# A change to a kernel

A Trainium2 kernel in Tile. Each change is traced through the code before it is run; then its result is given, and at the end why.

## The inputs

From the reference program:

~~~python
D_MODEL = 1024
BATCH = 1
SEQ = 1024
DEPTH = 1
DEC_BATCH = 8
DEC_SEQ = 4
PAST_LEN = 8192
PAGE_SIZE = 128
D_LRU = D_MODEL // 2
LRU_BLOCKS = 8
LRU_BW = D_LRU // LRU_BLOCKS
CONV_W = 4
LRU_C = 8.0
D_RWKV = D_MODEL - D_LRU
RWKV_HEAD = 64
RWKV_HEADS = D_RWKV // RWKV_HEAD
R_DECAY = 64
R_ICLR = 64
R_GATE = 128
D_MIX = D_LRU + D_RWKV
RWKV_PROJ_W = 3 * D_RWKV + R_DECAY + R_ICLR + R_GATE
IN_W = 2 * D_LRU + RWKV_PROJ_W
D_FF = 256 * ((8 * D_MODEL // 3 + 255) // 256)
N_MOD = 9
NORM_EPS = 1e-6
GN_EPS = 64e-5
L2_EPS = 1e-12
kernel_name = "hybrid_rglru_rwkv7_adaln_step"
~~~

The reference program's inputs, by name, type and shape:

~~~text
x_prompt: float32 [1, 1024, 1024]
x_sample: float32 [8, 4, 1024]
c_prompt: float32 [1, 1024]
c_sample: float32 [8, 1024]
state_lru_conv: float32 [1, 8, 3, 512]
state_lru_h: float32 [1, 8, 512]
state_rwkv_shift: float32 [1, 8, 1792]
state_rwkv_wkv: float32 [1, 8, 8, 64, 64]
w_ada: float32 [1, 1024, 9216]
b_ada: float32 [1, 9216]
ffn1_norm: float32 [1, 1024]
ffn1_w_gate: float32 [1, 1024, 2816]
ffn1_w_up: float32 [1, 1024, 2816]
ffn1_w_down: float32 [1, 2816, 1024]
mix_norm: float32 [1, 1024]
w_in: float32 [1, 1024, 2816]
w_out: float32 [1, 1024, 1024]
lru_conv_w: float32 [1, 4, 512]
lru_conv_b: float32 [1, 512]
lru_wx: float32 [1, 8, 64, 64]
lru_bx: float32 [1, 512]
lru_wa: float32 [1, 8, 64, 64]
lru_ba: float32 [1, 512]
lru_lambda: float32 [1, 512]
rwkv_mu: float32 [1, 1792]
rwkv_w0: float32 [1, 512]
rwkv_w2: float32 [1, 64, 512]
rwkv_a0: float32 [1, 512]
rwkv_a2: float32 [1, 64, 512]
rwkv_g2: float32 [1, 128, 512]
rwkv_k_k: float32 [1, 512]
rwkv_k_a: float32 [1, 512]
rwkv_r_k: float32 [1, 8, 64]
rwkv_ln_w: float32 [1, 512]
rwkv_ln_b: float32 [1, 512]
ffn2_norm: float32 [1, 1024]
ffn2_w_gate: float32 [1, 1024, 2816]
ffn2_w_up: float32 [1, 1024, 2816]
ffn2_w_down: float32 [1, 2816, 1024]
final_norm: float32 [1024]
~~~

## The kernel

This version passes the check below. Parts that the changes do not touch are left out, as marked.

~~~python
import numpy as np
from contextlib import ExitStack
import concourse.bass as bass
import concourse.tile as tile
from concourse import mybir
F32 = mybir.dt.float32
F32R = mybir.dt.float32r
AF = mybir.ActivationFunctionType
ALU = mybir.AluOpType
PSUM = bass.MemoryType.PSUM
D, NP, NB, TS = 1024, 1024, 8, 4
T = NP + NB * TS
KD = D // 128
DFF = 2816
NH = DFF // 128
CH = [(0, 384), (384, 384), (768, 288)]
PL = NP - 768
NORM_EPS = 1e-6
GROUPS = [(0, 3), (3, 4)] + [(g, g + 3) for g in range(4, 22, 3)]
DL = 0.6065306597126334
CL = 64
NC = NP // CL
GN_EPS = 64e-5
L2_EPS = 1e-12
V_N1, V_NM, V_N2, V_NF = 72, 80, 88, 96
V_CW, V_CB, V_BX, V_BA, V_LAM = 104, 120, 124, 128, 132
V_MU, V_W0, V_A0, V_KK, V_KA, V_RK, V_LNW, V_LNB = 136, 150, 154, 158, 162, 166, 170, 174
def trunk(tc, a):
    nc = tc.nc
    es = ExitStack()
    const = es.enter_context(tc.tile_pool(name="const", bufs=1, reuse_waits="tile"))
    PL_, m = {}, {}
    def split(raw, hi, lo):
        nc.scalar.activation(hi, raw, AF.Copy)
        nc.vector.tensor_tensor(lo, raw, hi.bitcast(F32), op=ALU.subtract)
    def weight(src):
        r = PL_["w"].tile([128, 1024], F32, "wr", "wr")
        nc.sync.dma_start(r if len(src.shape) == 2 else r.rearrange("p (k o) -> p k o", k=src.shape[1]), src)
        h = PL_["w"].tile([128, 1024], F32R, "wh", "wh")
        l = PL_["w"].tile([128, 1024], F32R, "wl", "wl")
        split(r, h, l)
        return h, l
    def mm3(ps, parts):
        n = len(parts)
        for i, (wh, wl, xh, xl) in enumerate(parts):
            nc.tensor.matmul(ps, wh, xl, start=(i == 0), stop=False)
            nc.tensor.matmul(ps, wl, xh, start=False, stop=False)
            nc.tensor.matmul(ps, wh, xh, start=False, stop=(i == n - 1))
    class Pool:
        def __init__(self, pool, bufs):
            self.pool, self.bufs = pool, bufs
        def tile(self, shape, dt, tag, name):
            return self.pool.tile(shape, dt, tag=tag, name=name, bufs=self.bufs[tag])
    def opened(ph, name, bufs, **kw):
        return Pool(ph.enter_context(tc.tile_pool(name=name, bufs=1, **kw, reuse_waits="tile")), bufs)
    P = opened(es, "ps", {"mm": 3, "q": 2, "wu": 2, "py": 1}, space=PSUM)
    fn = [0]
    def F(shape, name):
        fn[0] += 1
        return P.tile(shape, F32, tag=("mm", "q", "wu", "mm", "q", "wu", "mm")[fn[0] % 7], name=name)
    def MM(shape, name):
        return P.tile(shape, F32, tag="mm", name=name)
    def PY(shape, name):
        return P.tile(shape, F32, tag="py", name=name)
    vec = const.tile([128, 178], F32, name="vec")
    nc.sync.dma_start(vec, a["vec"])
    cT = const.tile([128, KD, 32], F32, name="cT")
    nc.vector.memset(cT, 0.0)
    ctr = const.tile([128, KD, 9], F32, name="ctr")
    nc.sync.dma_start(ctr, a["cT"])
    nc.scalar.activation(cT[:, :, 0:9], ctr, AF.Silu)
    ones = const.tile([128, 1], F32, name="ones")
    nc.vector.memset(ones, 1.0 / D)
    ident = const.tile([128, 128], F32, name="ident")
    from concourse.masks import make_identity
    make_identity(nc, ident)
    eps = const.tile([128, 1], F32, name="eps")
    nc.vector.memset(eps, NORM_EPS)
    hp = es.enter_context(tc.tile_pool(name="hp", bufs=1, reuse_waits="tile"))
    PL_["mc"] = es.enter_context(tc.tile_pool(name="mc", bufs=1, side="right", reuse_waits="tile"))
    mod = const.tile([128, 72, 9], F32, name="mod")
    E = const.tile([128, 9], F32, name="E")
# ... lines 83 to 85 left out
    def ada(b, ps_, sp):
        t0, st = (b, KD) if b < KD else (2 * b, 1)
        ps = ps_([128, 256], "adaps")
        for hf in range(2):
            w = PL_["w"].tile([128, 1024], F32, "wr", "wa").rearrange("p (q o) -> p q o", q=4)
# ... lines 91 to 96 left out
        r = sp.tile([128, 256], F32, tag="adar", name="adar")
# ... lines 98 to 104 left out
    def coeff(s, i, k, gcol):
        nc.vector.scalar_tensor_tensor(s[:, k, :], mod[:, 8 * i + k, :], 1.0,
                                       vec[:, gcol + k:gcol + k + 1].to_broadcast([128, 9]), op0=ALU.add, op1=ALU.mult)
    def rstd_of(ci, ps_, sp):
        c, n = CH[ci]
        b = n // 4
        acc = sp.tile([128, n], F32, tag="acc", name="nacc")
        for k in range(KD):
            if k == 0:
                nc.scalar.activation(acc, x[:, 0, c:c + n], AF.Square)
            else:
                sq = sp.tile([128, n], F32, tag="sq", name="nsq")
# ... lines 117 to 121 left out
        rn = sp.tile([128, 4], F32, tag="rn", name="rn")
# ... lines 123 to 127 left out
        rs = sp.tile([128, n], F32, tag="rs", name="nrs")
        nc.scalar.activation(rs, pb, AF.Copy)
        return rs
    def norm(k, ci, rs, sc, i_sh, h, sp):
        c, n = CH[ci]
        np_ = n if ci < 2 else PL
        t = sp.tile([128, n], F32, tag="t", name="nt")
        sh = mod[:, 8 * i_sh + k, :]
        nc.vector.scalar_tensor_tensor(t[:, 0:np_], x[:, k, c:c + np_], sc[:, k, 0:1], rs[:, 0:np_],
                                       op0=ALU.mult, op1=ALU.mult)
        hi, lo = h[ci][0][:, k, 0:np_], h[ci][1][:, k, 0:np_]
        nc.scalar.activation(hi, t[:, 0:np_], AF.Identity, bias=sh[:, 0:1])
        nc.vector.scalar_tensor_tensor(lo, t[:, 0:np_], sh[:, 0:1], hi.bitcast(F32), op0=ALU.add, op1=ALU.subtract)
    def norm_samples(rs, sc, i_sh, h, sp):
        t = sp.tile([128, KD, 32], F32, tag="t", name="nts")
        tk = t.rearrange("p k (b s) -> p k b s", b=NB)
        xs = x[:, :, NP:T]
        nc.vector.tensor_tensor(t, xs, rs[:, PL:PL + 32].unsqueeze(1).to_broadcast([128, KD, 32]), op=ALU.mult)
        nc.vector.tensor_tensor(tk, tk, sc[:, :, 1:9].unsqueeze(3).to_broadcast([128, KD, NB, TS]), op=ALU.mult)
        nc.vector.tensor_tensor(tk, tk, mod[:, 8 * i_sh:8 * i_sh + 8, 1:9].unsqueeze(3).to_broadcast([128, KD, NB, TS]), op=ALU.add)
        split(t, h[2][0][:, :, PL:PL + 32], h[2][1][:, :, PL:PL + 32])
    def acc_x(ps, ci, ob, g, gs):
        c, n = CH[ci]
        np_ = n if ci < 2 else PL
        nc.vector.scalar_tensor_tensor(x[:, ob, c:c + np_], ps[:, 0:np_], g[:, ob, 0:1], x[:, ob, c:c + np_],
                                       op0=ALU.mult, op1=ALU.add)
        if np_ < n:
            nc.vector.tensor_tensor(sacc[:, ob, :], ps[:, np_:n], sacc[:, ob, :], op=ALU.add)
    sacc = const.tile([128, KD, 32], F32, name="sacc")
    def add_samples(g):
        sv = sacc.rearrange("p k (b s) -> p k b s", b=NB)
        nc.vector.tensor_tensor(sv, sv, g[:, :, 1:9].unsqueeze(3).to_broadcast([128, KD, NB, TS]), op=ALU.mult)
        nc.vector.tensor_tensor(x[:, :, NP:T], x[:, :, NP:T], sacc, op=ALU.add)
    def ffn(pre, h, gc, sp, hid, done, bg=iter(())):
        nc.vector.memset(sacc, 0.0)
        for g0, g1 in GROUPS:
            ms = list(range(g0, g1))
            hid_t = []
            for m in ms:
# ... lines 167 to 170 left out
                fh = hid.tile([128, T], F32R, tag="fh", name="fh")
                fl = hid.tile([128, T], F32R, tag="fl", name="fl")
                hid_t.append((fh, fl))
                for ci, (c, n) in enumerate(CH):
# ... lines 175 to 179 left out
                    sg = sp.tile([128, n], F32, tag="t", name="sg")
                    nc.scalar.activation(sg, pg, AF.Silu)
                    hf = sp.tile([128, n], F32, tag="t", name="hf")
# ... lines 183 to 199 left out
    dram = es.enter_context(tc.tile_pool(name="dram", bufs=1, space=bass.MemoryType.DRAM))
    RW = 2304
    dC = [dram.tile([NP, RW], F32, name=f"dc{h}") for h in range(2)]
    MN = (256, 0)
    OV = (0, 2048)
    O2, OT, OG = 1024, 1536, 1792
    dKs = dram.tile([2, 2, 32, 2, 192], F32, name="dks")
    dM = dram.tile([4, NC, 128, 64], F32, name="dm")
    dGs = dram.tile([2, 2, 32, 2, 128], F32, name="dgs")
    dAs = dram.tile([128, 4, 2, 32], F32, name="das")
    dBV = dram.tile([2, 64, 2, 2, T], F32, name="dbv")
    dY = dram.tile([4, 128, T], F32, name="dy")
    dT1 = dram.tile([4, NC, 2, 32, 32], F32, name="dt1")
    def rows(h, off, n):
        return dC[h][:, off:off + n].rearrange("(c s) f -> s c f", s=CL)
    def smp(ap, w=TS):
        return ap.rearrange("p (b s) -> p b s", s=w)
    def chk(ap, w=CL):
        return ap.rearrange("p (c s) -> p c s", s=w)
    def mixer_consts():
        m = {}
        g2 = PL_['mc'].tile([128, 512], F32, name="g2w")
        nc.sync.dma_start(g2, a["g2"])
        m["g2"] = g2
        for n, sh in (("cmask", [128, 128]), ("smask", [32, 64]), ("bmask", [128, NB]), ("shiftT", [128, 14, NB]),
                      ("convT", [128, 4, NB, 3]), ("h0T", [128, 4, NB])):
            m[n] = PL_['mc'].tile(sh, F32, name=n)
            nc.sync.dma_start(m[n], a[n])
        bo = PL_['mc'].tile([128, 128], F32, name="bo")
# ... lines 229 to 232 left out
        hv = PL_['mc'].tile([128, 178], F32, name="hv")
        nc.vector.tensor_scalar(hv, vec, 0.5, None, op0=ALU.mult)
        m["hv"] = hv
        om = PL_['mc'].tile([128, 14], F32, name="om")
        nc.vector.tensor_scalar(om, vec[:, V_MU:V_MU + 14], -1.0, 1.0, op0=ALU.mult, op1=ALU.add)
        m["om"] = om
        oka = PL_['mc'].tile([128, 4], F32, name="oka")
        nc.vector.tensor_scalar(oka, hv[:, V_KA:V_KA + 4], -1.0, 1.0, op0=ALU.mult, op1=ALU.add)
        m["oka"] = oka
        m["shO"] = PL_['mc'].tile([128, 14, 9], F32, name="shO")
        m["cvO"] = PL_['mc'].tile([128, 4, 9, 3], F32, name="cvO")
        m["hO"] = PL_['mc'].tile([128, 4, 9], F32, name="hO")
        m["pc"] = PL_['mc'].tile([128, NC, 4], F32, name="pc")
        m["pcs"] = PL_['mc'].tile([128, 4, NB], F32, name="pcs")
        e2 = PL_['mc'].tile([128, 1], F32, name="gneps")
# ... lines 248 to 250 left out
        t = [PL_['mc'].tile([128, 4], F32, name=f"spt{i}") for i in range(5)]
# ... lines 252 to 264 left out
        m["sp4"] = PL_['mc'].tile([128, 4], F32, name="sp4")
        m["nsp8"] = PL_['mc'].tile([128, 4], F32, name="nsp8")
# ... lines 267 to 269 left out
        for n in ("lru_wx", "lru_wa"):
            w = PL_['mc'].tile([128, 4, 128], F32, name=n)
# ... lines 272 to 277 left out
    def proj(*tis):
        W = [weight(a["w_in"][ti]) for ti in tis]
        for ci, (c, n) in enumerate(CH):
            for j, w in enumerate(W):
                ps = MM([128, n], "pj") if len(W) == 1 else F([128, n], "pj")
                mm3(ps, [(w[0][:, 128 * k:128 * k + 128], w[1][:, 128 * k:128 * k + 128],
                          h2[ci][0][:, k], h2[ci][1][:, k]) for k in range(KD)])
                yield (ci, c, n, ps) if len(W) == 1 else (j, ci, c, n, ps)
    def evac_pad(R, pad, ps, ci, c, n):
        w = pad + TS
        o_ = pad + NP
        if ci < 2:
            nc.scalar.activation(R[:, pad + c:pad + c + n], ps, AF.Copy)
        else:
            nc.scalar.activation(R[:, pad + c:pad + NP], ps[:, 0:PL], AF.Copy)
            nc.scalar.activation(smp(R[:, o_:o_ + NB * w], w)[:, :, pad:w], smp(ps[:, PL:n]), AF.Copy)
    class Shifted:
        def __init__(self, mi):
            self.mi = mi
            self.xs = S("xs")
        def put(self, ci, c, n, ps):
# ... lines 299 to 306 left out
            if ci < 2:
                self.edge = PL_["sm_"].tile([128, 1], F32, tag="edge", name="edge", bufs=4)
# ... lines 309 to 315 left out
        def end(self):
            return self.xs
    def shifted(mi, wi):
        s = Shifted(mi)
        for p in proj(wi):
            s.put(*p)
        return s.end()
    qn = [0]
    def Q(shape, name):
        qn[0] += 1
        return P.tile(shape, F32, tag=("q", "wu")[qn[0] % 2], name=name)
    def gram(src, X, incl, swap):
        for c0 in range(0, NC, 8):
            pg = Q([128, 8, CL], "pgm")
            for c in range(8):
                t0 = CL * (c0 + c)
                for par in range(2):
                    v, o = slice(64 * par, 64 * par + 64), 64 * (par ^ swap)
                    nc.tensor.matmul(pg[o:o + 64, c], src[v, t0:t0 + CL], X[v, t0:t0 + CL], start=True, stop=True,
                                     tile_position=(64 * par, o))
            gm = PL_['sm_'].tile([128, 8, CL], F32, tag="gm", name="gm")
            nc.vector.tensor_tensor(gm, pg, m["cmask"][:, 64 * incl:64 * incl + 64].unsqueeze(1).to_broadcast([128, 8, CL]), op=ALU.mult)
            yield c0, gm
    def state_side(hp_, j, X):
        for h in range(2):
            nc.gpsimd.dma_start(rows(h, MN[h] + 128 * (4 * h + hp_) + 64 * j, CL), chk(X[64 * h:64 * h + 64, 0:NP]))
    def value_side(hp_, j, c0, gm):
        for h in range(2):
            nc.gpsimd.dma_start(rows(h, MN[h] + 128 * (4 * (1 - h) + hp_) + 64 * j, CL)[:, c0:c0 + 8], gm[64 * h:64 * h + 64])
    def prep_k(hp_, wa, k_=None):
# ... lines 346 to 348 left out
        for ci, (c, n) in enumerate(CH):
# ... lines 350 to 362 left out
        nc.vector.tensor_copy(m["pc"][:, :, hp_:hp_ + 1], Pp[:, :, CL:CL + 1])
# ... lines 364 to 366 left out
        st = Q([128, 9, 2], "st")
        rn = PL_['sm_'].tile([128, 9, 2], F32, tag="rn", name="rn")
# ... lines 369 to 387 left out
        A = S("A")
# ... lines 389 to 396 left out
        D_ = nc.gpsimd.dma_start
# ... lines 398 to 405 left out
    def grams_s(hp_, j, kt, bt, X):
        pg = [Q([32, 2, 32], "pgs") for par in range(2)]
        for kb, src in ((0, kt), (1, bt)):
            for par in range(2):
                v = slice(64 * par, 64 * par + 64)
                nc.tensor.matmul(pg[par][:, kb], src[v, NP:T], X[v, NP:T], start=True, stop=True, tile_position=(64 * par, 0))
        for par in range(2):
            gm = PL_['sm_'].tile([32, 2, 32], F32, tag="gms", name="gms")
            nc.vector.tensor_tensor(gm, pg[par], m["smask"][:, 32 * j:32 * j + 32].unsqueeze(1).to_broadcast([32, 2, 32]), op=ALU.mult)
            nc.gpsimd.dma_start(dGs[par, hp_ % 2, :, hp_ // 2].rearrange("s (k j t) -> s k j t", k=2, j=2)[:, :, j], gm)
    def prep_rv(hp_, kt, bt, Pp, Ps):
        col = lambda t, i: t[:, i + hp_:i + hp_ + 1]
        D_ = nc.gpsimd.dma_start
        r_ = shifted(hp_, 8 + hp_)
        nc.vector.tensor_tensor(chk(r_[:, 0:NP]), chk(r_[:, 0:NP]), Pp[:, :, 1:CL + 1], op=ALU.mult)
        nc.vector.tensor_tensor(smp(r_[:, NP:T]), smp(r_[:, NP:T]), Ps[:, :, 1:5], op=ALU.mult)
        state_side(hp_, 1, r_)
        D_(dAs[:, hp_, 1], r_[:, NP:T])
        bv = S("bv")
        nc.vector.tensor_tensor(bv, r_, kt, op=ALU.mult)
        rk = PL_['sm_'].tile([128, 128], F32, tag="rk", name="rk")
        nc.vector.tensor_scalar(rk, m["bo"], col(vec, V_RK), None, op0=ALU.mult)
        for c0, gm in gram(kt, r_, 1, 1):
            value_side(hp_, 1, c0, gm)
        for c0, gm in gram(bt, r_, 1, 0):
            for h in range(2):
                D_(rows(h, MN[h] + OG + 64 * hp_, CL)[:, c0:c0 + 8], gm[64 * h:64 * h + 64])
        grams_s(hp_, 1, kt, bt, r_)
        v_ = shifted(8 + hp_, 16 + hp_)
        for ci, (c, n) in enumerate(CH):
            ps = Q([128, n], "pbo")
            nc.tensor.matmul(ps, rk, bv[:, c:c + n], start=True, stop=True)
            nc.vector.tensor_tensor(bv[:, c:c + n], ps, v_[:, c:c + n], op=ALU.mult)
        for par in range(2):
            D_(dBV[hp_ % 2, :, hp_ // 2, par], bv[64 * par:64 * par + 64])
        for s in range(9):
            n = 128 if s < 8 else 32
            pt = Q([128, 3, 128], "ptr")
            for j, src in enumerate((kt, bt, v_)):
                nc.tensor.transpose(pt[0:n, j, :], src[:, 128 * s:128 * s + n], ident)
            if s % 2 == 0:
                kb = PL_['sm_'].tile([128, 2, 2, 3, 64], F32, tag="kbv", name="kbv", bufs=3)
            nc.scalar.activation(kb[0:n, s % 2].rearrange("p a j v -> p j a v"), pt[0:n].rearrange("p j (a v) -> p j a v", a=2), AF.Copy)
            if s == 8:
                nc.scalar.dma_start(dKs[:, hp_ % 2, :, hp_ // 2].rearrange("a t f -> t a f"), kb[0:32, 0].rearrange("p a j v -> p a (j v)"))
            elif s % 2:
                for par in range(2):
                    o2 = O2 + 64 * (4 * par + hp_)
                    for j, h, off in ((0, 1 - par, MN[1 - par] + o2), (1, par, MN[par] + o2), (2, 1 - par, OV[1 - par] + 64 * hp_)):
                        nc.scalar.dma_start(dC[h][128 * (s - 1):128 * (s + 1), off:off + 64].rearrange("(b r) f -> r b f", r=128), kb[:, :, par, j])
    def trow(par, g, s0, t0):
        off = MN[par] + OT + 64 * g + t0
        return dC[par][:, off:off + 32].rearrange("(c s) t -> c s t", s=CL)[:, s0:s0 + 32]
    def inverse(b):
        D_ = nc.gpsimd.dma_start
        M = PL_["iv"].tile([128, 32, 32], F32, tag="iM", name="iM")
        Tt = PL_["iv"].tile([128, 1024], F32, tag="iT", name="iT")
        tmp = PL_["iv"].tile([128, 1024], F32, tag="iX", name="iX")
# ... lines 464 to 466 left out
        for q, par, h, r0 in parts:
# ... lines 468 to 476 left out
        for q, par, h, r0 in parts:
# ... lines 478 to 482 left out
    def last_on(*engines):
        tr = nc.cur_bb.bb.instructions
        return [next(i for i in reversed(tr) if i.engine == e.engine) for e in engines]
    def merge(b, M, tmp):
        D_ = nc.gpsimd.dma_start
        st = ExitStack()
        for i in last_on(nc.tensor, nc.scalar, nc.sync):
            st.enter_context(tc.issue_after(i))
        mb = dM[2 * b:2 * b + 2].rearrange("g c s t -> (g c) s t")
        gc = slice(2 * b, 2 * b + 2)
        MA = M
        TX = tmp.rearrange("p (n t) -> p n t", t=32)
        for par in range(2):
            r0 = 64 * par
            nc.sync.dma_start(MA[r0:r0 + 32], mb[:, r0:r0 + 32, 32:64].rearrange("n s t -> s n t"))
            nc.sync.dma_start(TX[r0:r0 + 32], dT1[gc, :, par].rearrange("g c s t -> s (g c) t"))
            for g in range(2):
                nc.sync.dma_start(TX[r0 + 32:r0 + 64, NC * g:NC * g + NC], trow(par, 2 * b + g, 32, 32).rearrange("c s t -> s c t"))
        for half in range(2):
            pa = P.tile([128, NC, 32], F32, tag="py", name="pa")
            for n in range(NC):
                for par in range(2):
                    r0 = 64 * par
                    nc.tensor.matmul(pa[r0 + 32:r0 + 64, n, :], MA[r0:r0 + 32, NC * half + n, :], TX[r0:r0 + 32, NC * half + n, :],
                                     start=True, stop=True, tile_position=(r0, r0 + 32))
            for par in range(2):
                r0 = 64 * par + 32
                nc.scalar.activation(MA[r0:r0 + 32, NC * half:NC * half + NC], pa[r0:r0 + 32], AF.Copy)
        for half in range(2):
            pa = P.tile([128, NC, 32], F32, tag="py", name="pa")
            for n in range(NC):
                for par in range(2):
                    r0 = 64 * par
                    nc.tensor.matmul(pa[r0:r0 + 32, n, :], MA[r0 + 32:r0 + 64, NC * half + n, :], TX[r0 + 32:r0 + 64, NC * half + n, :],
                                     start=True, stop=True, tile_position=(r0 + 32, r0))
            for par in range(2):
                r0 = 64 * par
                nc.scalar.activation(TX[r0:r0 + 32, NC * half:NC * half + NC], pa[r0:r0 + 32], AF.Copy)
                D_(trow(par, 2 * b + half, 0, 32).rearrange("c s t -> s c t"), TX[r0:r0 + 32, NC * half:NC * half + NC])
        st.close()
    QS = [(q, q // 2, q % 2, slice(32 * q, 32 * q + 32)) for q in range(4)]
    def vterm(ps, gm, kb, stop):
        for g2 in range(2):
            for q, par, g1, qs in QS:
                nc.tensor.matmul(ps[qs, g2, :], gm[qs, g2, 0:32], kb[qs, g2, 128:192], start=(g2 == 0), stop=stop and g2 == 1,
                                 tile_position=(32 * q, 32 * q))
    def mterm(ps, gm, U):
        for g2 in range(2):
            for q, par, g1, qs in QS:
                nc.tensor.matmul(ps[qs, g2, :], gm[qs, g2, 64:96], U[qs, g2, :], start=True, stop=True, tile_position=(32 * q, 32 * q))
    def yterm(ps, gm, kb, U, j, start, stop):
        for g2 in range(2):
            for q, par, g1, qs in QS:
                nc.tensor.matmul(ps[qs, g2, :], gm[qs, g2, 32 + 64 * j:64 + 64 * j], kb[qs, g2, 128:192] if j == 0 else U[qs, g2, :],
                                 start=start and g2 == 0, stop=stop and g2 == 1, tile_position=(32 * q, 32 * q))
    def pairs(f):
        for g in range(4):
            for par in range(2):
                f(g, par, slice(64 * par, 64 * par + 64), g == 0)
    def chain():
        mm = nc.tensor.matmul
        def load(c):
            ch = PL_['rg'].tile([128, 2560], F32, tag="ch", name="ch")
            X2 = PL_['rg'].tile([128, 8, 64], F32, tag="X2", name="X2")
            for h in range(2):
                r = slice(64 * h, 64 * h + 64)
                nc.sync.dma_start(ch[r, 256 * h:256 * h + RW], dC[h][CL * c:CL * c + CL])
                nc.sync.dma_start(X2[r, 4 - 4 * h:8 - 4 * h].rearrange("p g v -> p (g v)"), dC[h][CL * c:CL * c + CL, OV[h]:OV[h] + 256])
            x1 = lambda par: ch[:, 0:256].rearrange("p (g v) -> p g v", g=4) if par else ch[:, 2304:2560].rearrange("p (g v) -> p g v", g=4)
            v4 = lambda o, n: ch[:, 256 + o:256 + o + n].rearrange("p (g t) -> p g t", t=64)
            return x1, X2, ch[:, 256:1280].rearrange("p (h j t) -> p h j t", h=8, j=2), v4(O2, 512), v4(OT, 256), v4(OG, 256)
        nxt = load(0)
        for par in range(2):
            nc.vector.memset(nxt[0](par)[64 * par:64 * par + 64], 0.0)
        for c in range(NC):
            x1, X2, L1, L2, tt, g2_ = nxt
            nxt = load(c + 1) if c + 1 < NC else None
            pcb = m["pc"][:, c, :].unsqueeze(2).to_broadcast([128, 4, 64])
            Sd = PL_['stp'].tile([128, 4, 64], F32, tag="Sd", name="Sd")
            for par in range(2):
                v = slice(64 * par, 64 * par + 64)
                nc.vector.tensor_tensor(Sd[v], x1(par)[v], pcb[v], op=ALU.mult)
            pw = P.tile([128, 4, 64], F32, tag="wu", name="pw")
            pairs(lambda g, par, v, st: mm(pw[v, g], L1[:, 4 * par + g, 0], x1(par)[:, g], start=True, stop=True, tile_position=(0, 64 * par)))
            W = PL_['stp'].tile([128, 4, 64], F32, tag="W", name="W")
            nc.scalar.activation(W, pw, AF.Copy)
            pu = P.tile([128, 4, 64], F32, tag="wu", name="pu")
            pairs(lambda g, par, v, st: mm(pu[v, g], tt[v, g], W[v, g], start=True, stop=True, tile_position=(64 * par, 64 * par)))
            nc.scalar.activation(X2[0:64, 0:4], pu[0:64], AF.Copy)
            nc.vector.tensor_copy(X2[64:128, 4:8], pu[64:128])
            pd = P.tile([128, 4, 64], F32, tag="wu", name="pd")
            pairs(lambda g, par, v, st: mm(pd[v, g], L2[:, 4 * par + g], X2[:, 4 * par + g], start=True, stop=True, tile_position=(0, 64 * par)))
            t = PL_['stp'].tile([128, 4, 64], F32, tag="t", name="St")
            nc.vector.tensor_tensor(t, pd, pcb, op=ALU.mult)
            if nxt:
                for par in range(2):
                    v = slice(64 * par, 64 * par + 64)
                    nc.vector.tensor_tensor(nxt[0](par)[v], t[v], Sd[v], op=ALU.add)
            else:
                nc.vector.tensor_tensor(t, t, Sd, op=ALU.add)
                nc.gpsimd.dma_start(a["p_wkv"], t)
            e = c % 2
            if e == 0:
                py = P.tile([128, 2, 4, 64], F32, tag="py", name="py")
            pairs(lambda g, par, v, st: mm(py[v, e, g], L1[:, 4 * par + g, 1], x1(par)[:, g], start=st and e == 0, stop=False, tile_position=(0, 64 * par)))
            pairs(lambda g, par, v, st: mm(py[v, e, g], g2_[v, g], X2[v, 4 * par + g], start=False, stop=(g == 3 and e == 1),
                                           tile_position=(64 * par, 64 * par)))
            if e:
                post(py.rearrange("p c a v -> p (c a) v"), CL * (c - 1))
    def group_norm(py, nh, o):
        tl = lambda n, sh: o(sh, F32, n)
        mu = tl("gmu", [128, nh])
        nc.vector.tensor_reduce(mu.unsqueeze(2), py, axis=mybir.AxisListType.X, op=ALU.add)
        nc.vector.tensor_scalar(mu, mu, 1.0 / 64, None, op0=ALU.mult)
        yc = tl("yc", [128, nh, 64])
        nc.vector.tensor_tensor(yc, py, mu.unsqueeze(2).to_broadcast([128, nh, 64]), op=ALU.subtract)
        sq = tl("ysq", [128, nh, 64])
        nc.scalar.activation(sq, yc, AF.Square)
        va = tl("gva", [128, nh])
        nc.vector.tensor_reduce(va.unsqueeze(2), sq, axis=mybir.AxisListType.X, op=ALU.add)
        nc.scalar.activation(va, va, AF.Sqrt, scale=1.0 / 64, bias=m["gneps"])
        nc.vector.reciprocal(va, va)
        nc.vector.tensor_tensor(yc, yc, va.unsqueeze(2).to_broadcast([128, nh, 64]), op=ALU.mult)
        return yc
    def gated(t0, w, src, o, tag):
        bv = o([128, 4, w], F32, "bvl")
        nc.gpsimd.dma_start(bv, dBV.rearrange("g v p a t -> (g v) (p a) t")[:, :, t0:t0 + w])
        o1 = o([128, 4, w], F32, "o1")
        for j in range(4):
# ... lines 612 to 615 left out
        pg = P.tile([128, 4, w], F32, tag=tag, name="pgt")
        for j in range(4):
            nc.tensor.matmul(pg[:, j], m["g2"][:, 128 * j:128 * j + 128], m["sgd"][:, t0:t0 + w], start=True, stop=True)
        for j in range(4):
            nc.vector.scalar_tensor_tensor(o1[:, j], o1[:, j], vec[:, V_LNB + j:V_LNB + j + 1], pg[:, j], op0=ALU.add, op1=ALU.mult)
        return o1
    def post(py, t0):
        o = lambda sh, dt, n: PL_["gn_"].tile(sh, dt, tag=n, name=n)
        yc = group_norm(py, 8, o)
        pt = P.tile([128, 2, 2, 2, CL], F32, tag="q", name="ptY")
        for c in range(2):
            for p in range(2):
                nc.tensor.transpose(pt[:, c, p].rearrange("p a t -> p (a t)"), yc[:, 4 * c + 2 * p:4 * c + 2 * p + 2].rearrange("p a b -> p (a b)"), ident)
        o1 = gated(t0, 2 * CL, lambda j: pt[:, :, j // 2, j % 2, :], o, "q")
        ci = t0 // 384
        hi, lo = m["y"][ci]
        c = t0 - CH[ci][0]
        split(o1, hi[:, 4:8, c:c + 2 * CL], lo[:, 4:8, c:c + 2 * CL])
    def post_s(py, o):
        yc = group_norm(py, 2, o)
        pt = P.tile([128, 128], F32, tag="mm", name="ptS")
        nc.tensor.transpose(pt, yc[:, 0:2].rearrange("p a b -> p (a b)"), ident)
        ys = o([128, 128], F32, "ys")
        nc.scalar.activation(ys, pt, AF.Copy)
        y2 = o([128, 4, 32], F32, "y2")
        for g2 in range(2):
            for g1 in range(2):
                for par in range(2):
                    q = 32 * (2 * par + g1)
                    nc.gpsimd.dma_start(y2[64 * g1:64 * g1 + 64, 2 * g2 + par], ys[64 * g2:64 * g2 + 64, q:q + 32])
        return gated(NP, 32, lambda j: y2[:, j].unsqueeze(1), o, "mm")
    def sample_rwkv():
        late = PL_["mc"].tile([128, 4, 32], F32, name="late")
        pa, pb = S("spa"), S("spb")
        lay = {"ar": (pa, 0, 256), "kb": (pa, 256, 384), "gm": (pa, 640, 256), "y2": (pa, 896, 128),
               "W0": (pb, 0, 128), "W1": (pb, 128, 128), "U0": (pb, 256, 128), "U1": (pb, 384, 128), "yc": (pb, 512, 128),
               "ysq": (pb, 640, 128), "bvl": (pb, 640, 128), "ys": (pb, 768, 128), "x2": (pb, 896, 64), "gmu": (pb, 960, 2), "gva": (pb, 962, 2)}
        def o(sh, dt, n):
            if n == "o1":
                return late
            t, c0, w = lay[n]
            r = t[:, c0:c0 + w]
            if len(sh) == 3:
                r = r.rearrange("p (a b) -> p a b", a=sh[1])
            if len(sh) == 4:
                r = r.rearrange("p (a b c) -> p a b c", a=sh[1], b=sh[2])
            return r
# ... lines 663 to 670 left out
        def from_state(j, ps_small):
            out = o([128, 2, 64], F32, f"W{j}")
            nc.vector.tensor_copy(out, ps_small)
            for g2 in range(2):
                ps = P.tile([128, NB, 64], F32, tag="mm", name="psS")
# ... lines 676 to 686 left out
        pw = P.tile([128, 2, 64], F32, tag="mm", name="pws")
        vterm(pw, gm, kb, True)
        W = from_state(0, pw)
        U = W
        for i in range(TS - 1):
            pu = P.tile([128, 2, 64], F32, tag="mm", name="pus")
            mterm(pu, gm, U)
            U = o([128, 2, 64], F32, f"U{i % 2}")
            nc.vector.tensor_tensor(U, pu, W, op=ALU.add)
        py = P.tile([128, 2, 64], F32, tag="mm", name="pys")
# ... lines 697 to 699 left out
        for g2 in range(2):
# ... lines 701 to 704 left out
            for l in range(2):
                g = 2 * g2 + l
                ps = P.tile([128, NB, 64], F32, tag="mm", name="psN")
# ... lines 708 to 717 left out
    def lru(f):
        col = lambda i: vec[:, i + f:i + f + 1]
        R = LR("R", 3 + NP + 56)
        Rs = smp(R[:, 3 + NP:3 + NP + 56], 7)
        nc.vector.memset(R[:, 0:3], 0.0)
        nc.vector.tensor_copy(Rs[:, :, 0:3], m["convT"][:, f])
        for ci, c, n, ps in proj(f):
            evac_pad(R, 3, ps, ci, c, n)
        nc.vector.tensor_copy(m["cvO"][:, f, 0, :], R[:, NP:NP + 3])
        nc.vector.tensor_copy(m["cvO"][:, f, 1:9, :], Rs[:, :, 4:7])
        xc = LR("xc")
        for j in (3, 0, 1, 2):
            w = vec[:, V_CW + 4 * j + f:V_CW + 4 * j + f + 1]
            for out, src in ((xc[:, 0:NP], R[:, j:j + NP]), (smp(xc[:, NP:T]), Rs[:, :, j:j + 4])):
                if j == 3:
                    nc.scalar.activation(out, src, AF.Identity, scale=w, bias=col(V_CB))
                else:
                    nc.vector.scalar_tensor_tensor(out, src, w, out, op0=ALU.mult, op1=ALU.add)
        gx, ga = LR("gx"), LR("ga")
        for ci, (c, n) in enumerate(CH):
            for w, dst, vb in ((m["wg"][0], gx, V_BX), (m["wg"][1], ga, V_BA)):
                ps = P.tile([128, n], F32, tag="mm", name="pgl")
                nc.tensor.matmul(ps, w[:, f, :], xc[:, c:c + n], start=True, stop=True)
                nc.scalar.activation(dst[:, c:c + n], ps, AF.Sigmoid, bias=col(vb))
        nc.vector.tensor_tensor(gx, gx, xc, op=ALU.mult)
        th = xc
        nc.scalar.activation(th, ga, AF.Tanh, scale=m["sp4"][:, f:f + 1])
        nc.scalar.activation(ga, ga, AF.Exp, scale=m["nsp8"][:, f:f + 1])
        nc.scalar.activation(th, th, AF.Sqrt)
        nc.vector.scalar_tensor_tensor(th, ga, 1.0, th, op0=ALU.add, op1=ALU.mult)
        nc.vector.tensor_tensor(gx, gx, th, op=ALU.mult)
        a0, b0 = smp(ga[:, NP:T])[:, :, 0:1], smp(gx[:, NP:T])[:, :, 0:1]
        t = PL_['sm_'].tile([128, NB, 1], F32, tag="lt", name="lt")
        nc.vector.tensor_tensor(t, a0, m["h0T"][:, f].unsqueeze(2), op=ALU.mult)
        nc.vector.tensor_tensor(b0, b0, t, op=ALU.add)
        nc.vector.memset(a0, 0.0)
        h = gx
        nc.vector.tensor_tensor_scan(h, ga, gx, 0.0, ALU.mult, ALU.add)
        nc.vector.tensor_copy(m["hO"][:, f, 0:1], h[:, NP - 1:NP])
        nc.vector.tensor_copy(m["hO"][:, f, 1:9].unsqueeze(2), smp(h[:, NP:T])[:, :, 3:4])
        ge = LR("ge")
        for ci, c, n, ps in proj(4 + f):
            nc.scalar.activation(ge[:, c:c + n], ps, AF.Gelu_apprx_tanh)
        nc.vector.tensor_tensor(ge, h, ge, op=ALU.mult)
        nc.gpsimd.dma_start(dY[f], ge)
    def w_out(done):
        for half in range(2):
            W = []
            for og in range(2):
                W.append([weight(a["w_out"][4 * half + 2 * j:4 * half + 2 * j + 2, :, 512 * og:512 * og + 512].rearrange("k p o -> p k o")) for j in range(2)])
                for ci, og_ in [(ci, og) for ci in range(3)] if half == 0 else [] if og == 0 else [(ci, g) for ci in range(3) for g in range(2)]:
                    c, n = CH[ci]
                    for o in range(4):
                        ps = MM([128, n], "po")
                        w = [(W[og_][k // 2], slice(512 * (k % 2) + 128 * o, 512 * (k % 2) + 128 * o + 128)) for k in range(4)]
                        mm3(ps, [(w[k][0][0][:, w[k][1]], w[k][0][1][:, w[k][1]],
                                  m["y"][ci][0][:, 4 * half + k], m["y"][ci][1][:, 4 * half + k]) for k in range(4)])
                        acc_x(ps, ci, 4 * og_ + o, g2c, None)
                    if half == 1 and og_ == 1:
                        if ci == 2:
                            add_samples(g2c)
                        done(ci)
    def h_tile(nm, ci):
        return tuple(hp.tile([128, KD, CH[ci][1]], F32R, tag=f"h{ci}{p}", name=f"h{ci}{p}{nm}") for p in "hl")
    def h_tiles(nm):
        return [h_tile(nm, ci) for ci in range(3)]
    def normed(nm, ps_, sp, sc, i_sh):
        h = []
        def done(ci):
            r = rstd_of(ci, ps_, sp)
            h.append(h_tile(nm, ci))
            for k in range(KD):
                norm(k, ci, r, sc, i_sh, h, sp)
            if ci == 2:
                norm_samples(r, sc, i_sh, h, sp)
        return h, done
    xT = a["xT"].rearrange("(k p) t -> p k t", p=128)
    sc1 = const.tile([128, KD, 9], F32, name="sc1")
    sc2 = const.tile([128, KD, 9], F32, name="sc2")
    sc3 = const.tile([128, KD, 9], F32, name="sc3")
    g1c = const.tile([128, KD, 9], F32, name="g1c")
    g3c = const.tile([128, KD, 9], F32, name="g3c")
    g2c = mod[:, 40:48, :]
    dX = dram.tile([128, KD, T], F32, name="dx")
    def ffn_pools(ph):
        hid = ph.enter_context(tc.tile_pool(name="hid", bufs=3, side="right", reuse_waits="tile"))
        sp = opened(ph, "sp", {"t": 3, "sq": 2, "acc": 1, "rs": 2, "adar": 1, "rn": 2}, side="right")
        return hid, sp
    with ExitStack() as ph:
        xp = ph.enter_context(tc.tile_pool(name="xp", bufs=1, reuse_waits="tile"))
        x = xp.tile([128, KD, T], F32, tag="x", name="x")
# ... lines 809 to 811 left out
        for ci, (c, n) in enumerate(CH):
# ... lines 813 to 835 left out
        h2, norm2 = normed("2", PY, sp, sc2, 3)
        def done(ci):
            norm2(ci)
            c, n = CH[ci]
            nc.sync.dma_start(dX[:, :, c:c + n], x[:, :, c:c + n])
        ffn("ffn1", h1, g1c, sp, hid, done, bg=bg)
        for _ in bg:
            pass
    with ExitStack() as ph:
        PL_["w"] = opened(ph, "w1", {"wr": 2, "wh": 2, "wl": 2}, side="right")
        ml = ph.enter_context(tc.tile_pool(name="ml", bufs=1, side="right", reuse_waits="tile"))
        wa = ph.enter_context(tc.tile_pool(name="wap", bufs=1, reuse_waits="tile")).tile([128, T], F32, name="wa")
        lr = opened(ph, "lr", {"r": 4})
        PL_["iv"] = ph.enter_context(tc.tile_pool(name="iv", bufs=1, reuse_waits="tile"))
        sl = opened(ph, "sl", {"s": 4})
        ll = opened(ph, "ll", {"l": 6})
        PL_["sm_"] = ph.enter_context(tc.tile_pool(name="sm", bufs=2, reuse_waits="tile"))
        def S(name, n=T):
            return sl.tile([128, n], F32, "s", name)
        def Lg(name, n=T):
            return ll.tile([128, n], F32, "l", name)
        def LR(name, n=T):
            return lr.tile([128, n], F32, "r", name)
        m["w2"] = ml.tile([128, 512], F32, name="w2a2")
# ... lines 860 to 864 left out
        nc.scalar.activation(wa[0:64], xw[0:64], AF.Tanh)
        nc.scalar.activation(wa[64:128], xw[64:128], AF.Copy)
        rst = m["rst"] = ml.tile([128, T], mybir.dt.bfloat16, name="rst")
        nc.vector.memset(rst, 1.0)
        nc.vector.memset(rst[:, 0:NP:CL], 0.0)
        nc.vector.memset(rst[:, NP:T:TS], 0.0)
        kp = [prep_k(0, wa, first[1].end()), prep_k(1, wa)]
        z = PL_["sm_"].tile([128, 8, CL], F32, tag="gm", name="zt").rearrange("p a b -> p (a b)")[0:32].rearrange("p (c t) -> p c t", t=32)
        nc.vector.memset(z, 0.0)
        for g in range(4):
            for par in range(2):
                nc.gpsimd.dma_start(trow(par, g, 32, 0).rearrange("c s t -> s c t"), z)
        iv0 = inverse(0)
        lru(0)
# ... lines 879 to 886 left out
        sgd = PL_["mc"].tile([128, T], F32, tag="sgd", name="sgd")
# ... lines 888 to 893 left out
        merge(1, *iv1)
        lru(3)
        late = sample_rwkv()
    PL_["w"] = opened(es, "w2", {"wr": 2, "wh": 4, "wl": 4}, side="right")
    x = es.enter_context(tc.tile_pool(name="xp2", bufs=1, reuse_waits="tile")).tile([128, KD, T], F32, tag="x", name="x2")
    with ExitStack() as ph:
        PL_["rg"] = ph.enter_context(tc.tile_pool(name="rg", bufs=2, side="right", reuse_waits="tile"))
        PL_["stp"] = opened(ph, "stp", {"Sd": 1, "W": 2, "t": 1}, side="right")
        PL_["gn_"] = opened(ph, "gn", {"gmu": 2, "gva": 2, "yc": 1, "ysq": 1, "bvl": 1, "o1": 1}, side="right")
        m["y"] = h_tiles("y")
        nc.vector.memset(sacc, 0.0)
        for c, n in CH:
            nc.sync.dma_start(x[:, :, c:c + n], dX[:, :, c:c + n])
        for f in range(4):
            yr = PL_["w"].tile([128, T], F32, "wr", "yr")
            nc.sync.dma_start(yr, dY[f])
            for ci, (c, n) in enumerate(CH):
                split(yr[:, c:c + n], m["y"][ci][0][:, f], m["y"][ci][1][:, f])
        split(late, m["y"][2][0][:, 4:8, PL:PL + 32], m["y"][2][1][:, 4:8, PL:PL + 32])
        with tc.high_priority(3000):
            chain()
        sp = opened(ph, "sp2", {"t": 2, "sq": 2, "acc": 1, "rs": 1, "rn": 1}, side="right")
        h3, norm3 = normed("3", MM, sp, sc3, 6)
        w_out(norm3)
        nc.sync.dma_start(a["shO"], m["shO"])
        nc.sync.dma_start(a["cvO"], m["cvO"])
        nc.sync.dma_start(a["hO"], m["hO"])
    with ExitStack() as ph:
        hid, sp = ffn_pools(ph)
        yT = a["yT"].rearrange("(k p) t -> p k t", p=128)
        def final(ci):
            c, n = CH[ci]
            r = rstd_of(ci, PY, sp)
            yo = hp.tile([128, KD, n], F32, tag=f"h{ci}h", name="yo")
            for k in range(KD):
                nc.vector.scalar_tensor_tensor(yo[:, k], x[:, k, c:c + n], vec[:, V_NF + k:V_NF + k + 1], r, op0=ALU.mult, op1=ALU.mult)
                if k % 4 == 3:
                    nc.sync.dma_start(yT[:, k - 3:k + 1, c:c + n], yo[:, k - 3:k + 1])
        ffn("ffn2", h3, g3c, sp, hid, final)
    es.close()
def layout(i):
    f = lambda n: np.asarray(i[n])
    L = {}
    xt = np.concatenate([f("x_prompt").reshape(NP, D), f("x_sample").reshape(NB * TS, D)], 0)
# ... lines 938 to 940 left out
    w = f("w_ada")[0].reshape(2, 4, 128, 72, 128)
    order = [t for j in range(KD) for t in (j, KD + j)] + list(range(2 * KD, 72))
    L["w_ada"] = w[:, :, :, order].reshape(2, 4, 128, 36, 256).transpose(3, 0, 2, 1, 4)
    for p in ("ffn1", "ffn2"):
        for n in ("gate", "up"):
# ... lines 946 to 964 left out
    L["smask"] = (np.concatenate([t > p, t >= p], 1) & np.tile(p // TS == t // TS, (1, 2)))[0:32].astype(np.float32)
    L["bmask"] = (p // TS == np.arange(NB)[None, :]).astype(np.float32)
    return {k: np.ascontiguousarray(v) for k, v in L.items()}
_OUTS = {"yT": (D, T), "p_wkv": (128, 4, 64), "s_wkv": (128, 4, NB, 64), "shO": (128, 14, 9), "cvO": (128, 4, 9, 3), "hO": (128, 4, 9)}
def kernel(**inputs):
# ... lines 970 to 974 left out
    for n, v in arrays.items():
        a[n] = nc.dram_tensor(f"in_{n}", v.shape, mybir.dt.from_np(v.dtype), kind="ExternalInput").ap()
    for n, shape in _OUTS.items():
        a[n] = nc.dram_tensor(f"out_{n}", shape, F32, kind="ExternalOutput").ap()
# ... lines 979 to 983 left out
    sh, cv, ho = g("shO"), g("cvO"), g("hO")
    pw = g("p_wkv").reshape(2, 64, 4, 64).transpose(2, 0, 3, 1).reshape(1, 1, 8, 64, 64)
# ... lines 986 to 993 left out
~~~

## The check

Each version is built for the chip and then run in the instruction-level simulator with its race detector on. The run must end, and the outputs must be finite and agree with the reference within bounds. A version can fail by a data race, a semaphore race, a deadlock, NaN or inf, wrong values, a read of memory that it has not written, or a refusal by the build. The simulator fills memory that was never written with NaN and refuses most reads of bytes that still belong to an earlier tile. Tile gives a tile its slot at its first write; tiles of one tag take their slots in the order in which the code first writes them, while other ready work may be reordered; a deadlock over slots is found when the kernel is built.

## Change 1, to the kernel above

~~~diff
--- before.py
+++ after.py
@@ -1,5 +1,5 @@
 import numpy as np
-from contextlib import ExitStack
+from contextlib import ExitStack, contextmanager
 import concourse.bass as bass
 import concourse.tile as tile
 from concourse import mybir
@@ -551,44 +551,66 @@
             x1 = lambda par: ch[:, 0:256].rearrange("p (g v) -> p g v", g=4) if par else ch[:, 2304:2560].rearrange("p (g v) -> p g v", g=4)
             v4 = lambda o, n: ch[:, 256 + o:256 + o + n].rearrange("p (g t) -> p g t", t=64)
             return x1, X2, ch[:, 256:1280].rearrange("p (h j t) -> p h j t", h=8, j=2), v4(O2, 512), v4(OT, 256), v4(OG, 256)
+        fill = w_out()
+        late, ready, wait = None, 0, 0
+        def need(n):
+            nonlocal wait
+            for _ in range(n):
+                if ready >= wait:
+                    wait = next(fill, 0) or 0
+        hot = lambda: tc.high_priority(3000)
         nxt = load(0)
         for par in range(2):
             nc.vector.memset(nxt[0](par)[64 * par:64 * par + 64], 0.0)
         for c in range(NC):
             x1, X2, L1, L2, tt, g2_ = nxt
-            nxt = load(c + 1) if c + 1 < NC else None
-            pcb = m["pc"][:, c, :].unsqueeze(2).to_broadcast([128, 4, 64])
-            Sd = PL_['stp'].tile([128, 4, 64], F32, tag="Sd", name="Sd")
-            for par in range(2):
-                v = slice(64 * par, 64 * par + 64)
-                nc.vector.tensor_tensor(Sd[v], x1(par)[v], pcb[v], op=ALU.mult)
-            pw = P.tile([128, 4, 64], F32, tag="wu", name="pw")
-            pairs(lambda g, par, v, st: mm(pw[v, g], L1[:, 4 * par + g, 0], x1(par)[:, g], start=True, stop=True, tile_position=(0, 64 * par)))
-            W = PL_['stp'].tile([128, 4, 64], F32, tag="W", name="W")
-            nc.scalar.activation(W, pw, AF.Copy)
-            pu = P.tile([128, 4, 64], F32, tag="wu", name="pu")
-            pairs(lambda g, par, v, st: mm(pu[v, g], tt[v, g], W[v, g], start=True, stop=True, tile_position=(64 * par, 64 * par)))
-            nc.scalar.activation(X2[0:64, 0:4], pu[0:64], AF.Copy)
-            nc.vector.tensor_copy(X2[64:128, 4:8], pu[64:128])
-            pd = P.tile([128, 4, 64], F32, tag="wu", name="pd")
-            pairs(lambda g, par, v, st: mm(pd[v, g], L2[:, 4 * par + g], X2[:, 4 * par + g], start=True, stop=True, tile_position=(0, 64 * par)))
-            t = PL_['stp'].tile([128, 4, 64], F32, tag="t", name="St")
-            nc.vector.tensor_tensor(t, pd, pcb, op=ALU.mult)
-            if nxt:
+            with hot():
+                nxt = load(c + 1) if c + 1 < NC else None
+                pcb = m["pc"][:, c, :].unsqueeze(2).to_broadcast([128, 4, 64])
+                Sd = PL_['stp'].tile([128, 4, 64], F32, tag="Sd", name="Sd")
                 for par in range(2):
                     v = slice(64 * par, 64 * par + 64)
-                    nc.vector.tensor_tensor(nxt[0](par)[v], t[v], Sd[v], op=ALU.add)
-            else:
-                nc.vector.tensor_tensor(t, t, Sd, op=ALU.add)
-                nc.gpsimd.dma_start(a["p_wkv"], t)
-            e = c % 2
-            if e == 0:
-                py = P.tile([128, 2, 4, 64], F32, tag="py", name="py")
-            pairs(lambda g, par, v, st: mm(py[v, e, g], L1[:, 4 * par + g, 1], x1(par)[:, g], start=st and e == 0, stop=False, tile_position=(0, 64 * par)))
-            pairs(lambda g, par, v, st: mm(py[v, e, g], g2_[v, g], X2[v, 4 * par + g], start=False, stop=(g == 3 and e == 1),
-                                           tile_position=(64 * par, 64 * par)))
-            if e:
-                post(py.rearrange("p c a v -> p (c a) v"), CL * (c - 1))
+                    nc.vector.tensor_tensor(Sd[v], x1(par)[v], pcb[v], op=ALU.mult)
+                pw = P.tile([128, 4, 64], F32, tag="wu", name="pw")
+                pairs(lambda g, par, v, st: mm(pw[v, g], L1[:, 4 * par + g, 0], x1(par)[:, g], start=True, stop=True, tile_position=(0, 64 * par)))
+                W = PL_['stp'].tile([128, 4, 64], F32, tag="W", name="W")
+                nc.scalar.activation(W, pw, AF.Copy)
+            need(1)
+            with hot():
+                pu = P.tile([128, 4, 64], F32, tag="wu", name="pu")
+                pairs(lambda g, par, v, st: mm(pu[v, g], tt[v, g], W[v, g], start=True, stop=True, tile_position=(64 * par, 64 * par)))
+                nc.scalar.activation(X2[0:64, 0:4], pu[0:64], AF.Copy)
+                nc.vector.tensor_copy(X2[64:128, 4:8], pu[64:128])
+            need(1)
+            if late:
+                with hot():
+                    post_b(*late)
+                late = None
+                ready += 2 * CL
+            with hot():
+                pd = P.tile([128, 4, 64], F32, tag="wu", name="pd")
+                pairs(lambda g, par, v, st: mm(pd[v, g], L2[:, 4 * par + g], X2[:, 4 * par + g], start=True, stop=True, tile_position=(0, 64 * par)))
+                t = PL_['stp'].tile([128, 4, 64], F32, tag="t", name="St")
+                nc.vector.tensor_tensor(t, pd, pcb, op=ALU.mult)
+                if nxt:
+                    for par in range(2):
+                        v = slice(64 * par, 64 * par + 64)
+                        nc.vector.tensor_tensor(nxt[0](par)[v], t[v], Sd[v], op=ALU.add)
+                else:
+                    nc.vector.tensor_tensor(t, t, Sd, op=ALU.add)
+                    nc.gpsimd.dma_start(a["p_wkv"], t)
+                e = c % 2
+                if e == 0:
+                    py = P.tile([128, 2, 4, 64], F32, tag="py", name="py")
+                pairs(lambda g, par, v, st: mm(py[v, e, g], L1[:, 4 * par + g, 1], x1(par)[:, g], start=st and e == 0, stop=False, tile_position=(0, 64 * par)))
+                pairs(lambda g, par, v, st: mm(py[v, e, g], g2_[v, g], X2[v, 4 * par + g], start=False, stop=(g == 3 and e == 1),
+                                               tile_position=(64 * par, 64 * par)))
+                if e:
+                    late = (post_a(py.rearrange("p c a v -> p (c a) v")), CL * (c - 1))
+            need(1)
+        post_b(*late)
+        for _ in fill:
+            pass
     def group_norm(py, nh, o):
         tl = lambda n, sh: o(sh, F32, n)
         mu = tl("gmu", [128, nh])
@@ -619,9 +641,12 @@
         for j in range(4):
             nc.vector.scalar_tensor_tensor(o1[:, j], o1[:, j], vec[:, V_LNB + j:V_LNB + j + 1], pg[:, j], op0=ALU.add, op1=ALU.mult)
         return o1
-    def post(py, t0):
-        o = lambda sh, dt, n: PL_["gn_"].tile(sh, dt, tag=n, name=n)
-        yc = group_norm(py, 8, o)
+    def gn_tile(sh, dt, n):
+        return PL_["gn_"].tile(sh, dt, tag=n, name=n)
+    def post_a(py):
+        return group_norm(py, 8, gn_tile)
+    def post_b(yc, t0):
+        o = gn_tile
         pt = P.tile([128, 2, 2, 2, CL], F32, tag="q", name="ptY")
         for c in range(2):
             for p in range(2):
@@ -760,23 +785,37 @@
             nc.scalar.activation(ge[:, c:c + n], ps, AF.Gelu_apprx_tanh)
         nc.vector.tensor_tensor(ge, h, ge, op=ALU.mult)
         nc.gpsimd.dma_start(dY[f], ge)
-    def w_out(done):
+    def w_out():
         for half in range(2):
             W = []
             for og in range(2):
                 W.append([weight(a["w_out"][4 * half + 2 * j:4 * half + 2 * j + 2, :, 512 * og:512 * og + 512].rearrange("k p o -> p k o")) for j in range(2)])
                 for ci, og_ in [(ci, og) for ci in range(3)] if half == 0 else [] if og == 0 else [(ci, g) for ci in range(3) for g in range(2)]:
                     c, n = CH[ci]
+                    if half and og_ == 0:
+                        yield min(c + n, NP)
                     for o in range(4):
                         ps = MM([128, n], "po")
                         w = [(W[og_][k // 2], slice(512 * (k % 2) + 128 * o, 512 * (k % 2) + 128 * o + 128)) for k in range(4)]
                         mm3(ps, [(w[k][0][0][:, w[k][1]], w[k][0][1][:, w[k][1]],
                                   m["y"][ci][0][:, 4 * half + k], m["y"][ci][1][:, 4 * half + k]) for k in range(4)])
                         acc_x(ps, ci, 4 * og_ + o, g2c, None)
+                        yield 0
                     if half == 1 and og_ == 1:
                         if ci == 2:
                             add_samples(g2c)
-                        done(ci)
+                        norm3(ci)
+    @contextmanager
+    def in_order(engine):
+        traced = nc.cur_bb.bb.instructions
+        n = len(traced)
+        yield
+        prev = None
+        for i in traced[n:]:
+            if i.engine == engine.engine:
+                if prev is not None:
+                    tc.add_manual_dep(i, prev.name, mybir.DependencyInfo(mybir.DependencyClass.NoSync, mybir.DependencyReason.DATA), reason="order")
+                prev = i
     def h_tile(nm, ci):
         return tuple(hp.tile([128, KD, CH[ci][1]], F32R, tag=f"h{ci}{p}", name=f"h{ci}{p}{nm}") for p in "hl")
     def h_tiles(nm):
@@ -891,9 +930,9 @@
         lru(2)
         prep_rv(2, *kp[2])
         prep_rv(3, *kp[3])
+        late = sample_rwkv()
         merge(1, *iv1)
         lru(3)
-        late = sample_rwkv()
     PL_["w"] = opened(es, "w2", {"wr": 2, "wh": 4, "wl": 4}, side="right")
     x = es.enter_context(tc.tile_pool(name="xp2", bufs=1, reuse_waits="tile")).tile([128, KD, T], F32, tag="x", name="x2")
     with ExitStack() as ph:
@@ -910,11 +949,10 @@
             for ci, (c, n) in enumerate(CH):
                 split(yr[:, c:c + n], m["y"][ci][0][:, f], m["y"][ci][1][:, f])
         split(late, m["y"][2][0][:, 4:8, PL:PL + 32], m["y"][2][1][:, 4:8, PL:PL + 32])
-        with tc.high_priority(3000):
-            chain()
         sp = opened(ph, "sp2", {"t": 2, "sq": 2, "acc": 1, "rs": 1, "rn": 1}, side="right")
         h3, norm3 = normed("3", MM, sp, sc3, 6)
-        w_out(norm3)
+        with in_order(nc.tensor):
+            chain()
         nc.sync.dma_start(a["shO"], m["shO"])
         nc.sync.dma_start(a["cvO"], m["cvO"])
         nc.sync.dma_start(a["hO"], m["hO"])
~~~

### Trace

1. Hunks in order.
 - The import adds `contextmanager`.
 - `chain` creates `fill = w_out()`, the counters `late, ready, wait` and `need`, cuts its body into `hot()` parts with `need(1)` between them, and defers the second half of `post` to the next even trip. It touches PSUM tags wu, py, q and mm.
 - `post` becomes `gn_tile`, `post_a` (group norm) and `post_b` (transposes, gate, split into `m["y"]`).
 - `w_out` becomes a generator that calls `norm3` itself.
 - `in_order` is new and adds manual edges between TensorE instructions.
 - `sample_rwkv()` moves ahead of `merge(1, *iv1)` and `lru(3)`.
 - `sp2` and `norm3` are made before `chain()`, and `chain()` runs inside `in_order(nc.tensor)`.

2. Names. `need` declares `nonlocal wait` and reads `ready`; both are locals of `chain`, assigned before the first call. `late` in `chain` is a local, distinct from trunk's `late`, which `split(late, ...)` has already used. `norm3` is a trunk variable read when the generator body runs, after `h3, norm3 = normed(...)`. `post_a`, `post_b` and `w_out` are defined before `chain()` is called. No unbound name remains.

3. Does the fill read `m["y"]` before `post_b` has written it? Such a read would be traced as a read of unwritten bytes. Half 0 reads `4 * half + k` = 0..3, which the `split(yr...)` lines write earlier. It gives (3+3)×4 = 24 yields of 0. Three calls of `need(1)` per trip consume these in c = 0..7.
 - Call 25, the first of c=8, loads the half-1 weights and reaches `yield min(c + n, NP)` = 384, so wait = 384.
 - `late` is set at c=1,3,5 and consumed at c=2,4,6, so ready = 384 by c=8. The rows written are t0 = 0, 128, 256, exactly columns 0..383.

4. Middle trips. ci=0 has eight yields, calls 26 to 33, ending in c=10. Call 34, first of c=11, emits `norm3(0)` and yields 768. ready is 640 after c=10, so `need` does nothing until c=12, where `post_b` with t0=640 raises ready to 768. The last `need(1)` of c=12 proceeds. For t0=640, `t0 // 384` is 1 and the local column is 256, ending at 384: inside ci=1.

5. Last trips. One call at c=12 and three at each of c=13, 14, 15 make ten. Eight yields finish ci=1; the ninth emits `norm3(1)` and yields min(1056, 1024) = 1024. At c=15 ready is 896, since t0=768 is consumed at c=14, so nothing more runs. After the loop `post_b(*late)` writes t0=896, and only then does `for _ in fill` run ci=2, `add_samples` and `norm3(2)`. Each read of half 1 follows its writes in traced order, and Tile makes the semaphores.

6. Does `norm3(ci)` take a live slot? `h_tile` uses tags `h{ci}{p}` in a pool with bufs=1, the same as `m["y"][ci]`. The h3 tile therefore waits for the release of y[ci]. For ci=0, all readers (half 0 in the first trips, half 1 calls 26..33) and all writers (t0 ≤ 256) are traced before `norm3(0)`. ci=1 and ci=2 follow the same order by steps 4 and 5. No accessor of y[ci] comes later, so no cycle of slots arises here.

7. Is the traced TensorE order feasible, now that it is forced? It is enough that every accessor of the tile that a new tile displaces is traced earlier.
 - wu (2): pw is read into W, pu into X2 and pd into t, each before the tile two later is written.
 - py (1): the tile of c=0,1 is read by `post_a` at c=1, before c=2 writes the next.
 - yc (1): `post_b` at c=2 transposes it, before c=3's `post_a`.
 - q (2): ptY and pgt, both consumed inside one `post_b`.
 - mm (3): po is drained by `acc_x` right after its `mm3`; `rstd_of` is partly left out, but its tiles are also traced in sequence.
 - rg (2): `load(c+1)` displaces the chunk c-1, whose last readers, the py matmuls, are traced in trip c-1.
 - Sd, t, W: each is consumed in its own trip.

 So the traced order itself is a valid schedule.

8. Weight slots: wh and wl have 4. Half 0 fills all four; half 1's pair for og=0 displaces half 0 og=0, whose matmuls precede, and the pair for og=1 displaces half 0 og=1. All are loaded before the yield of 384. `W[og_]` for `og_` 0 and 1 then exists. wr (2) is transient, and the four `yr` tiles precede it.

9. Edge direction in `in_order`: `tc.add_manual_dep(i, prev.name, ...)`. Could it point backwards and close a cycle with data edges? The form is from-instruction, then the name of the to-instruction, and `issue_after` is described as an edge to the earlier instruction from each later one. Hence i follows prev, which agrees with traced order. Were `traced` a snapshot rather than a live list, `traced[n:]` would be empty and only speed would be lost.

10. Can a NoSync edge weaken a needed wait? Both ends are TensorE. The Trainium skill's PSUM page says matmuls start and complete in program order, so PSUM writes land in issue order; TensorE cannot read PSUM, so no read-after-write exists between the two ends. The exception is different row tiles of one tiling mode writing one bank and quadrant. The matmuls `tile_position=(64 * par, 64 * par)` of par 0 and 1 go to partitions 0..63 and 64..127, different quadrants. po matmuls go to an mm tile, another bank. No new pair shares a bank and quadrant.

11. Accumulation in py: `start=st and e == 0` fires once per half, for g=0 at e=0, before the others. Fill matmuls between e=0 and e=1 start groups only in mm tiles, so the zero region of py's bank is not cleared in between. The bits hold.

12. Moving `sample_rwkv()`: does it need `merge(1)` or `lru(3)`? merge writes `trow(...)` in dC and the iv tiles; lru(3) writes dY[3], m["hO"] and m["cvO"]. The printed part of `sample_rwkv` reads dBV (all `prep_rv` calls precede), sgd (its tile precedes) and the mixer constants; the loads of ar, kb and gm are left out. The named arrays dAs, dKs and dGs are filled in `prep_k` and `prep_rv`. merge's `last_on` now picks the sample code's last instructions, all earlier, so those edges point backwards. spa and spb take s slots of tiles already finished; M and tmp live in iv.

13. Space: sp2 opens earlier but in the same phase, with rg, stp and gn still open as before. The sum is unchanged.

14. Shared data: `acc_x` on x and sacc is traced in the same relative order, and `add_samples` comes after all six ci=2 accumulations. `norm3(0)` reads only x columns 0..383, finished by then. Values should agree.

15. Weighing: no fault was found. The riskiest new access is the half-1 read of `m["y"]` between chain trips, closed by `if ready >= wait` with the yields 384, 768, 1024. Residual risk lies in unseen lines of `sample_rwkv` and in how the builder takes the forced order. The forecast is a pass.

Verdict before the run: it passes the check (chance of passing: 85 in 100).

### Result

The version passed the check.

## Why change 1 passed

A near version read memory that it had not written, or went out of bounds:

~~~text
RuntimeError: Attempt to read data for sbuf tensor h1ly_11970 (id: 909) accessed memory that's potentially conflicting with
  - h1l2_7317 (line 813, 
~~~

From that version to this one:

~~~diff
--- before.py
+++ after.py
@@ -553,6 +553,10 @@
             return x1, X2, ch[:, 256:1280].rearrange("p (h j t) -> p h j t", h=8, j=2), v4(O2, 512), v4(OT, 256), v4(OG, 256)
         fill = w_out()
-        need = lambda n: [next(fill, None) for _ in range(n)]
-        late = None
+        late, ready, wait = None, 0, 0
+        def need(n):
+            nonlocal wait
+            for _ in range(n):
+                if ready >= wait:
+                    wait = next(fill, 0) or 0
         hot = lambda: tc.high_priority(3000)
         nxt = load(0)
@@ -583,4 +587,5 @@
                     post_b(*late)
                 late = None
+                ready += 2 * CL
             with hot():
                 pd = P.tile([128, 4, 64], F32, tag="wu", name="pd")
@@ -788,4 +793,6 @@
                 for ci, og_ in [(ci, og) for ci in range(3)] if half == 0 else [] if og == 0 else [(ci, g) for ci in range(3) for g in range(2)]:
                     c, n = CH[ci]
+                    if half and og_ == 0:
+                        yield min(c + n, NP)
                     for o in range(4):
                         ps = MM([128, n], "po")
@@ -794,5 +801,5 @@
                                   m["y"][ci][0][:, 4 * half + k], m["y"][ci][1][:, 4 * half + k]) for k in range(4)])
                         acc_x(ps, ci, 4 * og_ + o, g2c, None)
-                        yield
+                        yield 0
                     if half == 1 and og_ == 1:
                         if ci == 2:
~~~

The easiest place to break is half 1 of `w_out`, whose `mm3` reads `m["y"][ci]` rows 4 to 7 while `chain` is still producing them two chunks at a time. `if ready >= wait` keeps it right. The generator stops at `yield min(c + n, NP)`, and `need` does not resume it until `ready += 2 * CL` has counted enough columns.

The near version called `next(fill, None)` unconditionally. Calls 1 to 24 are half 0, and calls 25 to 32 are ci=0. Those are safe, because columns 0 to 383 were written by c=6. Call 33, the last of c=10, starts ci=1, which needs columns 384 to 767. By then `post_b` had run for t0 = 0, 128, 256, 384 and 512, so 640 to 767 were missing until c=12.

`mm3` reads `xl` first, which is `h1ly`, and those bytes still belonged to `h1l2` of the same tag in `hp`. The message names that pair.

In the passing version ready is 640 at that point, below 768, so the generator stays put until t0=640 is written. The rule comes from the code and the message: Tile follows traced order, so a read traced before its write is not made to wait for it.

On a chip. No chip run of this version is shown, and a pass in the simulator leaves that open.

The trace in hindsight. The forecast was right. Steps 3 to 5 decided it: the 24 calls of half 0, the stops at 384, 768 and 1024, and ready values of 384, 640, 768 and 896 all recount correctly. Step 4 names the very place where the near version failed, ci=1 waiting for t0=640. One count is false: step 14 speaks of six ci=2 accumulations, but `acc_x` runs sixteen times for ci=2, eight in each half; the order that step states still holds.

The pass settles for the simulator the doubts left in steps 9 and 12 about the forced TensorE order and the earlier `sample_rwkv()`. Step 12 rested on left-out lines of `sample_rwkv` and `prep_k`; steps 7 and 14 partly on those of `rstd_of`. Whether the manual edges take effect as step 9 reads them is not shown by the pass.

To carry over. When a consumer is turned into a generator and interleaved with its producer's loop, count for each block of columns on which call its first read is traced and which writes are traced by then; a block that happens to fit says nothing about the next.
